# A change to a kernel

A Trainium2 kernel in Tile. Each change is traced through the code before it is run; then its result is given, and at the end why.

## The inputs

From the reference program:

~~~python
D_MODEL = 1024
BATCH = 1
SEQ = 1024
DEPTH = 1
CHUNK = 64
LEFT_CHUNKS = 8
BAND = (LEFT_CHUNKS + 1) * CHUNK
ATT_HEADS = 8
ATT_HEAD_DIM = 64
ATT_WIDTH = ATT_HEADS * ATT_HEAD_DIM
MAX_REL = 128
LRU_WIDTH = D_MODEL
LRU_BLOCKS = 16
LRU_BLOCK = LRU_WIDTH // LRU_BLOCKS
CONV_WIDTH = 4
LRU_C = 8.0
D_FF = 2816
N_SUB = 3
EPS = 1e-6
PROJ_SIZES = (ATT_WIDTH, ATT_WIDTH, ATT_WIDTH, LRU_WIDTH, LRU_WIDTH, D_MODEL, D_MODEL)
PROJ_WIDTH = sum(PROJ_SIZES)
kernel_name = "hybrid_chunked_attn_rglru_macaron_block"
_drawn_inputs = setup_inputs
def setup_inputs(seed: int = 0) -> dict:
    key = jax.random.key(seed)
    ks = jax.random.split(key, 24)
    L, D, F, W = DEPTH, D_MODEL, D_FF, LRU_WIDTH
    nrm = lambda k, shape, fan_in: jax.random.normal(k, shape, jnp.float32) * (fan_in ** -0.5)
    u = jax.random.uniform(ks[20], (L, W), jnp.float32, 0.9, 0.999)
    p = u ** (1.0 / LRU_C)
    lam = jnp.log(p) - jnp.log1p(-p)
    return {
        "x": jax.random.normal(ks[0], (BATCH, SEQ, D), jnp.float32),
        "c": jax.random.normal(ks[1], (BATCH, D), jnp.float32),
        "w_ada": nrm(ks[2], (L, D, N_SUB * 3 * D), D) * 0.5,
        "b_ada": 0.02 * jax.random.normal(ks[3], (L, N_SUB * 3 * D), jnp.float32),
        "norm_pre": 1.0 + 0.05 * jax.random.normal(ks[4], (L, N_SUB, D), jnp.float32),
        "norm_post": 1.0 + 0.05 * jax.random.normal(ks[5], (L, N_SUB, D), jnp.float32),
        "ffn1_w_gu": nrm(ks[6], (L, D, 2 * F), D),
        "ffn1_w_down": nrm(ks[7], (L, F, D), F),
        "w_in": nrm(ks[8], (L, D, PROJ_WIDTH), D),
        "rel_bias": 0.5 * jax.random.normal(ks[9], (L, ATT_HEADS, 2 * MAX_REL + 1), jnp.float32),
        "conv_w": nrm(ks[10], (L, CONV_WIDTH, W), CONV_WIDTH),
        "conv_b": 0.02 * jax.random.normal(ks[11], (L, W), jnp.float32),
        "lru_wa": nrm(ks[12], (L, LRU_BLOCKS, LRU_BLOCK, LRU_BLOCK), LRU_BLOCK),
        "lru_ba": 0.02 * jax.random.normal(ks[13], (L, W), jnp.float32),
        "lru_wx": nrm(ks[14], (L, LRU_BLOCKS, LRU_BLOCK, LRU_BLOCK), LRU_BLOCK),
        "lru_bx": 0.02 * jax.random.normal(ks[15], (L, W), jnp.float32),
        "lru_lambda": lam,
        "w_att_o": nrm(ks[16], (L, ATT_WIDTH, D), ATT_WIDTH),
        "w_rec_o": nrm(ks[17], (L, W, D), W),
        "w_out": nrm(ks[18], (L, D, D), D),
        "ffn2_w_gu": nrm(ks[19], (L, D, 2 * F), D),
        "ffn2_w_down": nrm(ks[21], (L, F, D), F),
    }
def setup_inputs(seed=0):
    import zlib
    import numpy as np
    out = dict(_drawn_inputs(seed))
    spreads = {}
    factors = {'norm_post': 3.156, 'rel_bias': 3.193, 'conv_b': 3.043, 'lru_ba': 26.935, 'lru_bx': 8.0}
    for name, (base, spread) in spreads.items():
        noise = np.random.default_rng([zlib.crc32(name.encode()), seed]).standard_normal(out[name].shape)
        drawn = base * np.exp(spread * noise) if base else spread * noise
        out[name] = __import__('jax').numpy.asarray(drawn.astype(out[name].dtype))
    for name, factor in factors.items():
        out[name] = (out[name] * factor).astype(out[name].dtype)
    return out
~~~

## The kernel

This version passes the check below. Parts that the changes do not touch are left out, as marked.

~~~python
from contextlib import ExitStack
from functools import partial
from types import SimpleNamespace
import concourse.bass as bass
import concourse.tile as tile
from concourse import mybir
from concourse.masks import make_identity
from concourse._compat import with_exitstack
F32 = mybir.dt.float32
F32R = mybir.dt.float32r
BF16 = mybir.dt.bfloat16
AF = mybir.ActivationFunctionType
ALU = mybir.AluOpType
PE_ENGINE = mybir.EngineType.PE
CORE_ENGINES = {PE_ENGINE, mybir.EngineType.DVE, mybir.EngineType.Activation, mybir.EngineType.Pool}
ALL_ENGINES = {
    mybir.EngineType.PE, mybir.EngineType.DVE, mybir.EngineType.Activation, mybir.EngineType.Pool, mybir.EngineType.SP
}
PSUM = bass.MemoryType.PSUM
DRAM = bass.MemoryType.DRAM
P = 128
S = 1024
D = 1024
KB = D // P
SB = S // P
DFF = 2816
NF = DFF // P
HEADS = 8
HD = 64
AW = 512
EPS = 1e-6
# ... lines 32 to 38 stand in the diff
GATES = (2, 0, 2, 4)
NORM_ACT = ()
DIRECT = {0: 4, 2: 3}
KEPT_FROM = 5
FIRST_HALF = (((0, 1), (), ()), ((2, 3), (0,), ()), ((), (1, 2), ()), ((), (3,), (0, 1)), ((), (), (2, 3)))
@with_exitstack
def kernel_body(
    ctx: ExitStack,
    tc: tile.TileContext,
    x, c, w_ada, b_ada, norm_pre, norm_post, ffn1_w_gu, ffn1_w_down, w_in, rel_rows,
    conv_w, conv_b, lru_wa, lru_ba, lru_wx, lru_bx, lru_lambda, w_att_o, w_rec_o,
    w_out, ffn2_w_gu, ffn2_w_down, out,
    upto: int = 3,
):
    nc = tc.nc
    x = x[0]
    out = out[0]
    w_ada = w_ada[0]
    w_in = w_in[0]
    cpool = ctx.enter_context(tc.tile_pool(name="cpool", bufs=1))
    hpool = ctx.enter_context(tc.tile_pool(name="hpool", bufs=16))
    wpool = ctx.enter_context(tc.tile_pool(name="wpool", bufs=4))
    pool = ctx.enter_context(tc.tile_pool(name="pool", bufs=1))
    dpool = ctx.enter_context(tc.tile_pool(name="dpool", bufs=1, space=DRAM))
    cnt = [0]
    tmp = [None]
    def nm(s):
        cnt[0] += 1
        return f"{s}_{cnt[0]}"
    def t4(name, dtype=F32, shape=(P, 1024)):
        return pool.tile(list(shape), dtype, tag="t4", bufs=22, name=nm(name))
    def tu(name, dtype=F32, shape=(P, 1024)):
        return tmp[0].tile(list(shape), dtype, tag="u", bufs=3, name=nm(name))
    def tv(name, shape=(P, 512)):
        return tmp[0].tile(list(shape), F32, tag="v", bufs=2, name=nm(name))
    def small(name, n=1):
        return cpool.tile([P, n], F32, tag=f"small{n}", bufs=12 if n == 1 else 2, name=nm(name))
    ident = cpool.tile([P, P], F32, name="ident")
    make_identity(nc, ident)
    ones_r = cpool.tile([P, P], F32R, name="ones_r")
    nc.vector.tensor_scalar(ones_r, ident, 0.0, 1.0, op0=ALU.mult, op1=ALU.add)
    ones = ones_r.bitcast(F32)
    nhalf = cpool.tile([P, 1], F32, name="nhalf")
    nc.vector.memset(nhalf, -0.5)
    ps = [None]
    nbank = [6]
    def bank(name):
        return ps[0].tile([P, 512], F32, tag="ps", bufs=nbank[0], name=nm(name))
# ... lines 87 to 90 left out
        return ps[0].tile([P, 512], F32, tag="tr", bufs=2, name=nm(name))
    colsA = cpool.tile([P, 104], F32, name="colsA")
    colsB = cpool.tile([P, 64], F32, name="colsB")
    def load_columns():
        rowsC = tu("rowsC", shape=(P, P))
        nc.scalar.dma_start(rowsC[0:8, :], c.rearrange("o (k p) -> (o k) p", p=P))
        rowsA = tu("rowsA", shape=(P, P))
# ... lines 98 to 109 left out
    def load_columns_b():
        rowsB = tu("rowsB", shape=(P, P))
# ... lines 112 to 121 left out
    def split(raw, hi, lo, eng=None):
        nc.scalar.copy(hi, raw)
        (eng or nc.vector).tensor_tensor(lo, raw, hi.bitcast(F32), op=ALU.subtract)
    def prep(src, shape, eng=None, spare=False):
        raw = wpool.tile(shape, F32, tag="raw", bufs=3, name=nm("raw"))
        nc.sync.dma_start(raw, src)
        if spare:
            hi, lo = t4("wh", F32R, shape), t4("wl", F32R, shape)
# ... lines 130 to 156 left out
    BANK = "needs a bank"
    def ada_acc(v, alloc):
        acc = alloc("acc")
        for k in range(KB):
            if raw_home[0] == "t4":
                raw = t4("rawa")
            elif raw_home[0] == "u":
                raw = tu("rawa")
            else:
                raw = wpool.tile([P, 1024], F32, tag="raw", bufs=3, name=nm("rawa"))
# ... lines 167 to 176 left out
    def ada_cols(v):
        acc = None
        for acc in ada_acc(v, tu):
# ... lines 180 to 187 left out
        sub, kind = divmod(v, 3)
        badd = colsA[:, 8 + v * 8 : 16 + v * 8]
        if kind == 0:
            nc.vector.tensor_tensor(scol[sub], pc[:, 0:KB], badd, op=ALU.add)
        else:
            sc = small("adat", KB)
            nc.vector.tensor_tensor(sc, pc[:, 0:KB], badd, op=ALU.add)
            nc.vector.scalar_tensor_tensor(
                acol[sub], sc, 1.0, colsA[:, 80 + sub * 8 : 88 + sub * 8], op0=ALU.add, op1=ALU.mult
# ... lines 197 to 200 left out
    class FirstModulation:
        def __init__(self, j0, n, per):
            self.j0, self.n, self.per, self.tiles = j0, n, per, []
        def load(self, q0=0, q1=None):
            width = self.n * P
            for q in range(q0, KB // self.per if q1 is None else q1):
                t = t4("rawa", shape=(P, self.per, 2, width))
# ... lines 208 to 239 left out
    gate_d = {sub: dpool.tile([P, D], F32, name=f"gate{sub}") for sub in (1, 2)}
    def load_gate(sub):
        gtile[sub] = tmp[0].tile([P, D], F32, tag="gate", bufs=1, name=nm("gate"))
        nc.sync.dma_start(gtile[sub], gate_d[sub])
    def ada_gate(sub, res_w, alloc=tu):
        v = sub * 3 + 2
# ... lines 246 to 250 left out
        gtile[sub] = g
        bb = tu("bb")
        nc.sync.dma_start(bb, brow(b_ada[0, v * D : (v + 1) * D]))
        for h in range(2):
            sl = slice(h * 512, (h + 1) * 512)
            ah, al = (tmp[0].tile([P, 512], F32R, tag="junk", bufs=2, name=nm("acch")) for _ in range(2))
            split(acc[:, sl], ah, al)
            yield BANK
            pg = trbank("pg")
            nc.tensor.matmul(pg, ones_r, ah, start=True, stop=False)
            nc.tensor.matmul(pg, ones_r, al, start=False, stop=True)
            nc.vector.tensor_tensor(g[:, sl], pg, bb[:, sl], op=ALU.add)
        bb2 = tu("bb2")
        nc.sync.dma_start(bb2, brow(norm_post[0, sub]))
        nc.vector.scalar_tensor_tensor(g, g, res_w, bb2, op0=ALU.mult, op1=ALU.mult)
        if sub in gate_d:
            nc.sync.dma_start(gate_d[sub], g)
        yield
    bgq = []
    at = [None]
    def bg(n=1, banks=True):
        for _ in range(n):
            while bgq and (banks or at[0] is not BANK):
                try:
                    at[0] = next(bgq[0])
                    break
                except StopIteration:
                    at[0] = None
                    bgq.pop(0)
    def bg_flush():
        while bgq:
            bg()
    def rstd_of(src, eps):
        junk = tmp[0].tile([P, D], BF16, tag="junk", bufs=2, name=nm("junk"))
        r = small("rstd")
        nc.scalar.activation(junk, src, AF.Square, scale=D ** -0.5, accum_out=r)
        nc.gpsimd.tensor_scalar(r, r, eps, None, op0=ALU.add)
        nc.gpsimd.tensor_tensor(r, r, nhalf, op=ALU.pow)
        return r
    def new_h():
        hh = [hpool.tile([P, S], F32R, tag="h", bufs=16, name=nm("hh")) for _ in range(KB)]
        hl = [hpool.tile([P, S], F32R, tag="h", bufs=16, name=nm("hl")) for _ in range(KB)]
        return hh, hl
    def lo_h(sh, k, h32, hh, hl, eng=None):
        sl = slice(sh * 512, (sh + 1) * 512)
        (eng or nc.vector).tensor_tensor(hl[k][:, sl], h32, hh[k][:, sl].bitcast(F32), op=ALU.subtract)
    whole_h = {}
    def evac_h(sub, sh, k, pt, hh, hl, on_act, with_lo=True, eng=None):
# ... lines 299 to 305 stand in the diff
            h32 = tv("h32")
        if on_act:
            nc.scalar.activation(h32, pt, AF.Identity, bias=sf, scale=sc)
        else:
            nc.vector.tensor_scalar(h32, pt, sc, sf, op0=ALU.mult, op1=ALU.add)
        if with_lo:
            lo_h(sh, k, h32, hh, hl, eng)
        return h32
    def make_h(sub, sh, xhs, hh, hl, ks=range(KB), on_act=(1, 0), eng=None):
        for k in ks:
            pt = trbank("pt")
            for i in range(4):
                nc.tensor.transpose(pt[:, i * P : (i + 1) * P], xhs[i][:, k * P : (k + 1) * P], ident)
            evac_h(sub, sh, k, pt, hh, hl, on_act[k % 2], eng=eng)
    class Epilogue:
        def __init__(self, sub, xin, xout, eps, make):
            self.sub, self.xin, self.xout, self.eps, self.make = sub, xin, xout, eps, make
            self.y, self.r, self.r2, self.xr = {}, {}, {}, {}
            self.ready, self.todo = [], []
        def fetch(self, sb, alloc=tu):
            if sb < SB and sb not in self.xr:
                self.xr[sb] = alloc("xr")
                nc.sync.dma_start(self.xr[sb], self.xin[sb * P : (sb + 1) * P, :])
        def push(self, sb, y):
            if sb == SB - 1:
                self.drain(2)
            if sb < LATE:
                self.update(sb - 1)
            self.put(sb, y)
            self.norm(sb - 3)
            if sb < LATE:
                self.square(sb - 1)
            else:
                self.norm(4)
            self.fetch(sb + 1, t4 if sb == SB - 2 else tu)
        def put(self, sb, y):
            self.fetch(sb)
            self.y[sb] = y
            self.r[sb] = rstd_of(y, self.eps)
            nc.vector.tensor_tensor(y, y, gtile[self.sub], op=ALU.mult)
        def update(self, sb):
            if sb not in self.r:
                return
            xr, y = self.xr[sb], self.y[sb]
            nc.vector.scalar_tensor_tensor(xr, y, self.r.pop(sb), xr, op0=ALU.mult, op1=ALU.add)
# ... lines 351 to 357 left out
        def norm(self, sb):
            if sb not in self.r2:
                return
            if sb in NORM_ACT:
                nc.scalar.activation(self.y[sb], self.xr[sb], AF.Copy, scale=self.r2.pop(sb))
            else:
                nc.vector.tensor_scalar(self.y[sb], self.xr[sb], self.r2.pop(sb), None, op0=ALU.mult)
            if sb % 4 == 3:
                self.ready += [(sb // 4, k) for k in range(KB)]
        def drain(self, n, **kw):
            for _ in range(min(n, len(self.ready))):
                half, k = self.ready.pop(0)
                self.make(half, [self.y[half * 4 + i] for i in range(4)], (k,), **kw)
        def finish(self, head, wait=HEAD_WAIT):
            for i, _ in enumerate(head):
                if i >= wait or (self.ready and self.ready[0][0] == 0):
                    self.drain(1)
                if i == 0:
                    for sb in (SB - 3, SB - 2, SB - 1):
                        self.update(sb)
                    self.norm(SB - 3)
                if i == 1:
                    self.square(SB - 3)
                    self.square(SB - 2)
                if i == 2:
                    self.square(SB - 1)
                    self.norm(SB - 3)
                if i == 3:
                    self.norm(SB - 2)
                if i == 5:
                    self.norm(SB - 1)
            self.drain(KB)
        def push_last(self, sb, y, pd):
            self.fetch(sb)
            xr = self.xr[sb]
            g = gtile[self.sub]
            sq = [small("sq"), small("sq")]
            halves = [slice(0, 512), slice(512, 1024)]
            junk = [tmp[0].tile([P, D], BF16, tag="junk", bufs=2, name=nm("junk")) for _ in range(2)]
# ... lines 397 to 409 left out
    def mm3(dst, w, kk, xhk, xlk, sh, first, last):
        sl = slice(sh * 512, (sh + 1) * 512)
        wh, wl = w
        nc.tensor.matmul(dst, wh[:, kk, :], xhk[:, sl], start=first, stop=False)
        nc.tensor.matmul(dst, wh[:, kk, :], xlk[:, sl], start=False, stop=False)
        nc.tensor.matmul(dst, wl[:, kk, :], xhk[:, sl], start=False, stop=last)
    def proj(w, xh, xl, shs=(0, 1), n=KB):
        dst = [bank("pj") for _ in shs]
        for k in range(n):
            for d, sh in zip(dst, shs):
                mm3(d, w, k, xh[k], xl[k], sh, k == 0, k == n - 1)
        return dst
    ORDER = (1, 2, 6, 5, 7, 3, 4)
    def ffn(sub, w_gu, w_down, hh, hl, xin, xout):
        w_gu, w_down = w_gu[0], w_down[0]
        act_d = dpool.tile([DFF, S], F32, name=f"act{sub}")
        act_s = dpool.tile([DFF, S], F32, name=f"acts{sub}")
        down_s = dpool.tile([DFF, D], F32, name=f"downs{sub}")
        direct = DIRECT[sub]
        h1, h2 = slice(0, 512), slice(512, 1024)
# ... lines 430 to 437 left out
        def load(fb, i):
            if fb >= NF or (fb, i) in wts or (fb, i) in raws:
                return
            spare = fb == 2 and sub == 0
            shape = [P, KB, P]
            if spare or fb > direct and i == 1:
                raw = t4("sr", F32, shape)
            elif fb == 1 and sub == 0:
                raw = tu("sr", F32, shape)
            else:
                raw = wpool.tile(shape, F32, tag="raw", bufs=3, name=nm("raw"))
# ... lines 449 to 451 left out
        def cut(fb, i):
            if (fb, i) not in raws:
                return
            raw, spare = raws.pop((fb, i))
            shape = [P, KB, P]
            if spare:
                hi, lo = t4("sh", F32R, shape), t4("sl", F32R, shape)
# ... lines 459 to 461 left out
            split(raw, hi, lo, nc.gpsimd if fb < direct and sub == 0 else nc.vector)
            wts[fb, i] = hi, lo
        def load_half(fb, i, half):
            shape = [P, KB, P]
            if half == 0:
                if fb == 2:
                    raw = t4("sr", F32, shape)
                elif fb == 1:
                    raw = tu("sr", F32, shape)
                else:
                    raw = wpool.tile(shape, F32, tag="raw", bufs=3, name=nm("raw"))
# ... lines 473 to 481 left out
        def cut_high(fb, i, half):
            raw, spare = raws[fb, i]
            shape = [P, KB, P]
            if half == 0:
                if spare:
                    wts[fb, i] = t4("sh", F32R, shape), t4("sl", F32R, shape)
                else:
                    wts[fb, i] = tuple(wpool.tile(shape, F32R, tag=t, bufs=4, name=nm(t)) for t in ("wh", "wl"))
            ks = slice(half * 4, half * 4 + 4)
            nc.scalar.copy(wts[fb, i][0][:, ks], raw[:, ks])
        def cut_low(fb, i, half):
            ks = slice(half * 4, half * 4 + 4)
            hi, lo = wts[fb, i]
            raw = raws[fb, i][0]
            nc.vector.tensor_tensor(lo[:, ks], raw[:, ks], hi[:, ks].bitcast(F32), op=ALU.subtract)
            if half == 1:
                raws.pop((fb, i))
        def part(fb, sh, k):
            for i in range(2):
                if k == 0:
                    acc[fb, sh, i] = bank("pj")
                mm3(acc[fb, sh, i], wts[fb, i], k, hh[k], hl[k], sh, k == 0, k == KB - 1)
        def high_first(fb, sh, k):
            sl = slice(sh * 512, (sh + 1) * 512)
            xh, xl = hh[k][:, sl], hl[k][:, sl]
            if k == 0:
                for i in range(2):
                    acc[fb, sh, i] = bank("pj")
            for m in (xh, xl):
                for i in range(2):
                    wh, wl = wts[fb, i]
                    for w in (wh, wl) if m is xh else (wh,):
                        nc.tensor.matmul(
                            acc[fb, sh, i], w[:, k, :], m, start=k == 0 and m is xh and w is wh, stop=k == KB - 1 and m is xl
                        )
        def finish(fb, sh, alloc=None):
            gate_mul(fb, sh, acc.pop((fb, sh, 0)), acc.pop((fb, sh, 1)), alloc or tv)
        def fetch_raw():
            for i in range(2):
                load(0, i)
            load(1, 0)
        def fetch(n):
            for fb in range(n):
                for i in range(2):
                    load(fb, i)
# ... lines 527 to 587 stand in the diff
            nc.vector.tensor_tensor(hl[kk][:, h2], dif[kk], hh[kk][:, h2].bitcast(F32), op=ALU.subtract)
        summing = sums()
        def sum_step(n=1):
            for _ in range(n):
                next(summing, None)
        def moving(i, kk):
            if i in (4, 5, 6):
                t = hs[i, kk]
                return t[:, 0], t[:, 1]
            k, sl = {1: (kk, h1), 2: (kk + 4, h1), 3: (kk + 4, h2), 7: (kk, h2)}[i]
            return hh[k][:, sl], hl[k][:, sl]
        mixed, first_sum = {}, {}
        first_of = [None]
        def mix(fb, i):
            if fb >= NF:
                return
            g, u = raws[fb, 0][0], raws[fb, 1][0]
            a, b, c, e = g[:, :4], g[:, 4:], u[:, :4], u[:, 4:]
            def pool(out, p, q, op):
                nc.gpsimd.tensor_tensor(out, p, q, op=op)
            if i == 1:
                s1 = first_sum[fb] = tv("wsum", shape=(P, 4, P))
                pool(s1, c, e, ALU.add)
                pool(c, a, c, ALU.subtract)
            s1 = first_sum[fb]
            src = {1: a, 2: b, 6: a, 5: s1, 7: c, 3: b, 4: e}[i]
            if i == 6:
                pool(a, s1, a, ALU.subtract)
            tag = ("wh", "wl")[ORDER.index(i) % 2]
            t = wpool.tile([P, 2, 4, P], F32R, tag=tag, bufs=4, name=nm("wm"))
            nc.scalar.copy(t[:, 0], src)
            nc.vector.tensor_tensor(t[:, 1], src, t[:, 0].bitcast(F32), op=ALU.subtract)
            if i == 6:
                pool(b, b, a, ALU.subtract)
            mixed[fb, i] = t
        def product(fb, i, dst, first, last):
            t = mixed.pop((fb, i))
            for kk in range(4):
                xh, xl = moving(i, kk)
                nc.tensor.matmul(dst, t[:, 0, kk, :], xh, start=first and kk == 0, stop=False, skip_group_check=True)
                nc.tensor.matmul(dst, t[:, 0, kk, :], xl, start=False, stop=False, skip_group_check=True)
                nc.tensor.matmul(dst, t[:, 1, kk, :], xh, start=False, stop=last and kk == 3, skip_group_check=True)
        def block(fb, after):
            act, uv, pp = t4("act"), (tu if sub == 2 else t4)("mixes"), tu("pp", shape=(P, 512))
            low, upp, u, v = act[:, h1], act[:, h2], uv[:, h1], uv[:, h2]
# ... lines 633 to 635 left out
            def run(i, dst, first):
                product(fb, i, dst, first, True)
# ... lines 638 to 642 left out
            nc.scalar.activation(low, u, AF.Silu)
# ... lines 644 to 649 left out
            nc.scalar.copy(pp, b3)
            after(5)
            run(7, chain, False)
            vec(pp, chain, pp)
            after(7)
            run(3, b3, False)
            vec(v, b3, v)
            nc.scalar.activation(upp, v, AF.Silu)
            vec(upp, upp, pp, ALU.mult)
            after(3)
            run(4, chain, False)
            vec(low, low, chain, ALU.mult)
            after(4)
            nc.sync.dma_start(act_d[fb * P : (fb + 1) * P, :], act)
            if fb % 2 == 0:
                first_of[0] = act
            elif fb - 1 >= direct:
                kept[fb - 1, fb] = first_of[0], act
        def head():
            for fb in range(2):
                for k in range(KB):
                    part(fb, 0, k)
                    yield
                finish(fb, 0)
            load(2, 0)
            load(2, 1)
            for k in range(KB):
                yield
                part(0, 1, k)
            finish(0, 1, tu)
            cut(2, 0)
            cut(2, 1)
            for k in range(KB):
                part(1, 1, k)
                sum_step()
            finish(1, 1, tu)
        def up_phase(started):
            for fb in range(started, direct):
                for i in range(2):
                    load(fb, i)
                    cut(fb, i)
            for i in range(2):
                load(direct, i)
            mixed_first = 0
            for fb in range(started, direct):
# ... lines 695 to 701 stand in the diff
            def first_needs():
                sum_step(100)
                for i in ORDER[:4]:
                    if (direct, i) not in mixed:
                        mix(direct, i)
                        yield
                for kk in range(4):
                    differences(kk)
                    yield
                for i in ORDER[4:]:
                    mix(direct, i)
                    yield
            needs = first_needs()
# ... lines 715 to 723 stand in the diff
            load(direct + 1, 0)
            load(direct + 1, 1)
            for fb in range(direct, NF):
                def after(i):
                    mix(fb + 1, i)
                    next(jobs, None)
                    if i == 3:
                        if next(early, BANK) is BANK and sub == 0:
                            raw_home[0] = "u"
                            bg(1)
                            raw_home[0] = "raw"
                    if fb == NF - 1 and i in ORDER[4:]:
                        units.fetch(ORDER[4:].index(i) + 1)
                ready[0] = fb
                block(fb, after)
                for i in range(2):
                    raws.pop((fb + 1, i), None)
                    load(fb + 2, i)
            ready[0] = NF
        PAIRS = NF // 2
        STREAM = (1, 2, 6, 5, 7, 3, 4)
        act_of = {1: (act_d, 0, 0), 2: (act_d, 1, 0), 4: (act_d, 1, 1), 6: (act_s, 0, 0),
                  7: (act_s, 0, 1), 3: (act_s, 1, 0), 5: (act_s, 1, 1)}
        down_of = {1: (w_down, 0, 0), 2: (w_down, 1, 0), 3: (w_down, 1, 1), 5: (down_s, 0, 0),
                   7: (down_s, 0, 1), 4: (down_s, 1, 0), 6: (down_s, 1, 1)}
        ready = [0]
        def rows(t, fb):
            return t[fb * P : (fb + 1) * P, :]
        kept = {}
        def pair_load(j, weights):
            if not weights and (2 * j, 2 * j + 1) in kept:
                return kept.pop((2 * j, 2 * j + 1))
            src = w_down if weights else act_d
            top, bot = t4("top"), t4("bot")
            nc.sync.dma_start(top, rows(src, 2 * j))
            nc.sync.dma_start(bot, rows(src, 2 * j + 1))
            return top, bot
        def pair_steps(j, weights, top, bot):
            t1, t2, b1, b2 = top[:, h1], top[:, h2], bot[:, h1], bot[:, h2]
            add, sub_ = ALU.add, ALU.subtract
            if weights:
                return (t1, t2, t1, sub_), (t2, b2, t2, sub_), (b2, b2, t1, sub_), (b1, b1, b2, sub_)
            return (b2, t2, b2, add), (t2, t1, t2, sub_), (t1, b2, t1, sub_), (b1, b1, t1, sub_)
        def all_sums():
            reload_ = [j for j in range(PAIRS) if 2 * j < direct]
# ... lines 769 to 773 left out
            def step(hurry=False):
                nonlocal n
                n += 1
                while ending and (hurry or ending[0][0] + 2 <= n):
                    _, dst, j, tiles = ending.pop(0)
                    for k in range(2):
                        nc.scalar.dma_start(rows(dst, 2 * j + k), tiles[k])
                if todo and not loaded and not ending:
                    loaded.append((*todo[0], *pair_load(*todo.pop(0))))
# ... lines 783 to 785 left out
            while todo or loaded or later:
                if later and ready[0] > 2 * later[0] + 1:
                    j = later.pop(0)
                    job = j, False, *pair_load(j, False)
                elif loaded:
                    job = loaded.pop()
# ... lines 792 to 802 left out
        class Units:
# ... lines 804 to 810 left out
            def load(self, n):
                while self.loaded < min(n, len(self.order)):
                    p, j = self.order[self.loaded]
                    if self.loaded % 2 and p in STREAM[:4]:
                        raw = t4("rawd", F32, (P, 2, 512))
                    else:
                        raw = wpool.tile([P, 2, 512], F32, tag="raw", bufs=3, name=nm("rawd"))
                    for o, (t, k, half) in enumerate((act_of[p], down_of[p])):
                        nc.sync.dma_start(raw[:, o], rows(t, 2 * j + k)[:, (h1, h2)[half]])
                    self.raws[p, j] = raw
                    self.loaded += 1
            def fetch(self, n):
                self.load(n)
                while self.n < min(n, len(self.order)):
                    p, j = self.order[self.n]
                    raw = self.raws.pop((p, j))
                    if p == STREAM[-1] and j >= KEPT_FROM:
                        hi, lo = t4("dh", F32R, (P, 2, 512)), t4("dl", F32R, (P, 2, 512))
# ... lines 829 to 833 left out
            def take(self, p, j, ahead):
# ... lines 835 to 837 left out
                return self.got.pop((p, j))
        units = Units()
        def down_phase(make, ahead):
            epi = Epilogue(sub, xin, xout, EPS, make)
            half = SB // 2
            tail = make is None
            def mm(dst, i, ops, first, last):
                hi, lo = ops
                tk = slice(i * P, (i + 1) * P)
                for n, (a_, w_) in enumerate(((hi, hi), (hi, lo), (lo, hi))):
                    nc.tensor.matmul(
                        dst, a_[:, 0, tk], w_[:, 1, :], start=first and n == 0, stop=last and n == 2,
# ... lines 850 to 852 left out
            def copy(sb, sl, src):
                if sb not in yacc:
                    yacc[sb] = t4("yacc")
# ... lines 856 to 858 left out
            reads = {
                1: ((copy, 0, h1),), 2: ((add, 0, h1),), 6: ((copy, 0, h2),),
                5: ((copy, half, h2), (add, 0, h2)), 7: ((add, half, h2),), 3: ((add, 0, h2),),
            }
            chain = [bank("px"), bank("px"), trbank("px"), trbank("px")]
            tr_home[0], raw_home[0] = "ps", "t4"
            for p in STREAM[:-1]:
                own = p in (1, 6, 7)
                dst = chain if own else [bank("pv") for _ in range(4)]
                for j in range(PAIRS):
                    ops = units.take(p, j, 3)
                    for i in range(half):
                        mm(dst[i], i, ops, j == 0 and p not in (6, 7), j == PAIRS - 1)
                    next(jobs, None)
                    bg(1, own)
                    if p == 3 and j % 2 == 1:
                        n = (0, 1, 2, 3, SB - 1)[j // 2]
                        epi.fetch(n, tu if n < 3 else t4)
                if p == 2:
                    for _ in jobs:
# ... lines 879 to 882 left out
                for op, sb0, sl in reads[p]:
                    for i in range(half):
                        op(sb0 + i, sl, dst[i])
# ... lines 886 to 902 left out
            for i in range(half):
# ... lines 904 to 914 left out
                copy(sb, h1, chain[i])
# ... lines 916 to 925 left out
            if ahead:
                epi.finish(ahead.head(), L_WAIT)
# ... lines 928 to 931 left out
        return SimpleNamespace(
            run=run, load=load, cut=cut, load_half=load_half, cut_half=cut_half, cut_low=cut_low, high_first=high_first, cut_high=cut_high, part=part, finish=finish, sum_step=sum_step,
# ... lines 934 to 937 left out
    def lru_constants():
# ... lines 939 to 941 left out
        ax, ee, den, s_, s2, pl = (col(n) for n in ("ax", "ee", "den", "s", "s2", "pl"))
# ... lines 943 to 952 left out
        v.tensor_tensor(s2, s_, s_, op=ALU.mult)
        v.tensor_scalar(pl, s2, 1.0 / 15, 1.0 / 13, op0=ALU.mult, op1=ALU.add)
        for q in (11, 9, 7, 5, 3, 1):
            v.tensor_tensor(pl, pl, s2, op=ALU.mult)
# ... lines 957 to 970 left out
    def lru_phase(hh, hl, tail):
        rec_h, rec_l = [], []
        def gate_w(b):
            raw = wpool.tile([P, 2, P], F32, tag="raw", bufs=3, name=nm("rawg"))
# ... lines 975 to 982 left out
        def xr_part(b, sh, pj, st):
            sl = slice(sh * 512, (sh + 1) * 512)
            if sh == 0:
                st["xr"], st["xc"] = tu("xr"), t4("xc")
# ... lines 987 to 991 left out
        def conv(b, st):
# ... lines 993 to 999 left out
            for sh in range(2):
# ... lines 1001 to 1004 left out
                nc.vector.tensor_tensor(l, xc[:, sl], h.bitcast(F32), op=ALU.subtract)
                st["xh"].append(h)
                st["xl"].append(l)
        def yr_part(b, sh, pj, st):
            sl = slice(sh * 512, (sh + 1) * 512)
            if sh == 0:
                st["y"] = t4("y") if b < 2 else tmp[0].tile([P, S], F32, tag="gate", bufs=1, name=nm("y"))
            nc.scalar.copy(st["y"][:, sl], pj)
            if sh == 1:
                st["g"] = tu("g")
# ... lines 1015 to 1020 left out
        def gates(b, st, wts):
            wh, wl = wts
            tr, ti = t4("tr"), t4("ti")
            for sh in range(2):
                sl = slice(sh * 512, (sh + 1) * 512)
                for i, (dst, bias) in enumerate(((tr, lru["ha"]), (ti, lru["hx"]))):
                    pg = trbank("pgate") if i == 0 else bank("pgate")
                    mm3(pg, (wh, wl), i, st["xh"][sh], st["xl"][sh], 0, True, True)
                    nc.scalar.activation(dst[:, sl], pg, AF.Tanh, bias=bias[:, b : b + 1], scale=0.5)
            st["tr"], st["ti"] = tr, ti
        def scan(b, st):
            tr, ti = st["tr"], st["ti"]
            cp, cm = lru["cp"][:, b : b + 1], lru["cm"][:, b : b + 1]
            a, q = t4("a"), t4("q")
# ... lines 1035 to 1043 left out
            rh, rl = t4("rh", F32R), t4("rl", F32R)
            nc.scalar.copy(rh, a)
            nc.vector.tensor_tensor(rl, a, rh.bitcast(F32), op=ALU.subtract)
            rec_h.append(rh)
            rec_l.append(rl)
        st = [dict() for _ in range(KB)]
# ... lines 1050 to 1060 left out
        def head():
            for b in range(2):
                d = [bank("pj"), bank("pj")]
                for k in range(KB):
                    for i, kind in enumerate("xy"):
                        mm3(d[i], wts.got[kind, b], k, hh[k], hl[k], 0, k == 0, k == KB - 1)
# ... lines 1067 to 1069 left out
        def rest():
            for kind, part in (("x", xr_part), ("y", yr_part)):
                (pj,) = proj(wts.got[kind, 0], hh, hl, (1,))
                part(0, 1, pj, st[0])
            conv(0, st[0])
            for b in range(KB):
                n = b + 1
                shs = (1,) if n == 1 else (0, 1)
                if n < KB:
                    for sh, pj in zip(shs, proj(wts["x", n], hh, hl, shs)):
# ... lines 1080 to 1082 left out
                if n < KB:
                    for sh, pj in zip(shs, proj(wts["y", n], hh, hl, shs)):
# ... lines 1085 to 1098 left out
    def rec_out_phase(hh, hl, rec_h, rec_l, wts, part):
        def gate(n):
            tg = tu("tg")
            for sh, pj in enumerate(proj(wts["gr", n], hh, hl)):
# ... lines 1103 to 1117 left out
    def att_phase(hh, hl, wts0, tg_dram, n_ga):
# ... lines 1119 to 1125 left out
        ):
# ... lines 1127 to 1157 left out
            def pproj(w, sh):
# ... lines 1159 to 1161 left out
                for k in range(KB):
                    for i, (a, b) in enumerate(((wh, hh), (wh, hl), (wl, hh))):
# ... lines 1164 to 1169 left out
            def qk(p, out_t):
                src = wts0 if p == 0 else wts
                q0, q1 = t4("q0", F32R), t4("q1", F32R)
                sc = HD ** -0.5
                for sh in range(2):
# ... lines 1175 to 1178 left out
                    nc.vector.scalar_tensor_tensor(
                        q0[up, sl], pj[lo_], sc, q0[lo_, sl].bitcast(F32), op0=ALU.mult, op1=ALU.subtract
                    )
                    nc.vector.scalar_tensor_tensor(
                        q1[lo_, sl], pj[up], sc, q1[up, sl].bitcast(F32), op0=ALU.mult, op1=ALU.subtract
                    )
                    yield 1.0
                kt = [[t4("k0h", F32R), t4("k0l", F32R)], [t4("k1h", F32R), t4("k1l", F32R)]]
                for sh in range(2):
                    sl = slice(sh * 512, (sh + 1) * 512)
                    pj = yield from pproj(src["k", p], sh)
                    for h, own in enumerate((lo_, up)):
# ... lines 1191 to 1193 left out
                        nc.vector.tensor_tensor(kl[own, sl], pj[own], kh[own, sl].bitcast(F32), op=ALU.subtract)
# ... lines 1195 to 1197 left out
            def vproj(half, out_t):
                vt = []
                for sp in range(4):
                    pv = bank("pv")
                    for j in range(2):
                        tk = slice((2 * sp + j) * P, (2 * sp + j + 1) * P)
                        dst = pv[:, j * 256 : (j + 1) * 256]
                        for k in range(KB):
                            wh, wl = wts["v", half, k // 4]
                            kk = k % 4
                            for i, (a, b) in enumerate(((hh, wh), (hh, wl), (hl, wh))):
                                nc.tensor.matmul(
                                    dst, a[k][:, tk], b[:, kk, :], start=k == 0 and i == 0, stop=k == KB - 1 and i == 2
                                )
                                yield 0.5
                    t = t4("vt", F32R)
# ... lines 1214 to 1216 left out
                    nc.vector.tensor_tensor(t5[:, :, 1:3, :], src, t5[:, :, 0::3, :].bitcast(F32), op=ALU.subtract)
# ... lines 1218 to 1276 left out
            def probs_t(u, pe):
# ... lines 1278 to 1286 left out
                nc.vector.tensor_tensor(lo, src, hi.bitcast(F32), op=ALU.subtract)
                return tt
            def values(u, tt):
# ... lines 1290 to 1293 left out
                if p not in atts:
                    atts[p] = (t4("atth", F32R), t4("attl", F32R))
                pv = pvs[0]
                dst = pv[:, qb % 2, :, :].rearrange("p a n -> p (a n)")
                for i in range(nk):
                    nc.tensor.matmul(
                        dst, vslice(p, h, kb0 + i), tt[:, i, :, :].rearrange("p a n -> p (a n)"),
                        start=i == 0, stop=i == nk - 1,
                    )
                if qb % 2 == 1:
# ... lines 1304 to 1312 left out
                    nc.vector.tensor_tensor(al[own, cols], of[own], ah[own, cols].bitcast(F32), op=ALU.subtract)
# ... lines 1314 to 1321 left out
            def weight_of(p):
                return sum({"qk": 96.0, "v": 96.0, "ga": 48.0}[k] for k, _ in plan[p])
            with tc.manual_schedule(engines={PE_ENGINE}):
                load_bias(0)
                for _ in qk(0, qkt):
                    pass
                pe_next = scores(units[0])
                for _ in vproj(0, vts):
# ... lines 1330 to 1332 left out
                def fill(share):
                    nonlocal gen, credit
                    credit += share
                    while gen is not None and credit > 0:
                        try:
                            credit -= next(gen)
# ... lines 1339 to 1373 left out
    def merge_phase(hh, hl, att_h, att_l, tg_dram, n_ga, part):
# ... lines 1375 to 1386 left out
        def gate(n):
            tg = tu("tga")
            if n < n_ga:
                nc.sync.dma_start(tg, tg_dram[n * P : (n + 1) * P, :])
            else:
                for sh, pj in enumerate(proj(wts["ga", n], hh, hl)):
# ... lines 1393 to 1395 left out
        for i, n in enumerate(order):
            tg = nxt
            pr = tu("part")
# ... lines 1399 to 1406 left out
            h, l = t4("mh", F32R), t4("ml", F32R)
            nc.scalar.copy(h, tg)
            nc.vector.tensor_tensor(l, tg, h.bitcast(F32), op=ALU.subtract)
            mh[n], ml[n] = h, l
        return mh, ml
    def out_phase(mh, ml, xin, xout, make, ahead):
# ... lines 1413 to 1422 left out
        def mm(dst, sb, w, kp):
            wh, wl = w
            tk = slice(sb * P, (sb + 1) * P)
            for t in range(2):
                k = kp * 2 + t
                nc.tensor.matmul(dst, mh[k][:, tk], wh[:, t, :], start=k == 0, stop=False)
                nc.tensor.matmul(dst, mh[k][:, tk], wl[:, t, :], start=False, stop=False)
                nc.tensor.matmul(dst, ml[k][:, tk], wh[:, t, :], start=False, stop=k == KB - 1)
        def put(sb, dh, po):
            if dh == 0:
                ys[sb] = t4("y")
            nc.scalar.copy(ys[sb][:, dh * 512 : (dh + 1) * 512], po)
        def group(sh, dh, between):
            po = [bank("po") for _ in range(4)]
# ... lines 1437 to 1445 left out
        with tc.manual_schedule(engines=CORE_ENGINES):
# ... lines 1447 to 1470 left out
            epi.finish(ahead.head(), HEAD_WAIT)
# ... lines 1472 to 1477 left out
    def startup(f1, hh, hl):
# ... lines 1479 to 1481 left out
        def load_x(sbs):
            for sb in sbs:
                xt[sb] = t4("x0")
# ... lines 1485 to 1503 left out
        def h_act(sh, k, on_act=True):
            return evac_h(0, sh, k, tp.pop((sh, k)), hh, hl, on_act, False)
        def h_lo(sh, k, h32):
            lo_h(sh, k, h32, hh, hl)
        def h_all(sh, k, on_act=True):
# ... lines 1509 to 1522 left out
        def setting(st, j):
            st.set(cols.pop((st, j)), j, j + 1)
        s0, s1, s2, s3 = stages
# ... lines 1526 to 1528 left out
        s1.load(0, 2)
        load_w(0, (2,))
        s1.load(2, 4)
# ... lines 1532 to 1539 left out
        def warming(sb, n):
            for _ in range(n):
# ... lines 1542 to 1563 left out
        s2.load()
# ... lines 1565 to 1567 left out
        s1.sum(0, 1)
# ... lines 1569 to 1572 left out
        s1.sum(1, KB, ch(0))
        columns(s1, 0)
        trans(0, 2)
        s1.sum(1, 2, ch(1))
        setting(s1, 0)
        h = h_act(0, 2)
        s1.sum(2, 5, ch(1))
        h_lo(0, 2, h)
        s1.sum(5, KB, ch(1))
        f1.high_first(0, 0, 2)
        f1.part(1, 0, 2)
        columns(s1, 1)
# ... lines 1585 to 1587 left out
        s2.sum(0, 1)
        setting(s1, 1)
        h = h_act(0, 3)
        s2.sum(1, 3)
# ... lines 1592 to 1595 left out
        s2.sum(3, 6)
        s2.sum(6, KB, ch(0))
        f1.part(2, 0, 3)
        columns(s2, 0)
        trans(0, 4)
        for fb in range(3):
# ... lines 1602 to 1604 left out
        setting(s2, 0)
        h = h_act(0, 4)
        f1.cut_low(0, 1, 1)
        s2.sum(6, KB, ch(1))
        h_lo(0, 4, h)
        f1.high_first(0, 0, 4)
        columns(s2, 1)
# ... lines 1612 to 1615 left out
        setting(s2, 1)
# ... lines 1617 to 1624 left out
        f1.high_first(0, 0, 5)
        f1.part(1, 0, 5)
        mean_x(5)
        mean_x(6)
        f1.part(2, 0, 5)
        columns(s3, 0)
        trans(0, 6)
        setting(s3, 0)
        h = h_act(0, 6)
        s3.sum(6, KB, ch(1))
        h_lo(0, 6, h)
        mean_x(7)
        f1.load(3, 0)
        f1.high_first(0, 0, 6)
        columns(s3, 1)
        trans(0, 7)
        setting(s3, 1)
        h_all(0, 7)
        norm_x(4)
        norm_x(5, True)
        f1.part(1, 0, 6)
        f1.part(2, 0, 6)
        f1.load(3, 1)
        skew_bias_rows()
        norm_x(6)
        norm_x(7, True)
        f1.part(0, 0, 7)
        f1.part(1, 0, 7)
        trans(1, 0)
        h_all(1, 0)
        f1.part(2, 0, 7)
        trans(1, 1)
        f1.finish(0, 0, tu)
        h_lo(1, 1, h_act(1, 1, True))
        trans(1, 2)
        for k in range(KB):
            f1.part(0, 1, k)
            if k + 2 < KB:
                h_lo(1, k + 2, h_act(1, k + 2, k % 2 == 0))
            if k < 2:
                f1.finish(k + 1, 0, tu)
            if k + 3 < KB:
                trans(1, k + 3)
        f1.finish(0, 1)
        for fb in (1, 2):
            for k in range(KB):
                f1.part(fb, 1, k)
                f1.sum_step()
            f1.finish(fb, 1)
    x1 = dpool.tile([S, D], F32, name="x1")
    x2 = dpool.tile([S, D], F32, name="x2")
    early = mixer_constants()
    with tc.tile_pool(name="psA", bufs=1, space=PSUM) as psA, tc.tile_pool(name="tmpA", bufs=1) as tmpA:
        ps[0], tmp[0] = psA, tmpA
        with tc.manual_schedule(engines=ALL_ENGINES):
            hh, hl = new_h()
            f1 = ffn(0, ffn1_w_gu, ffn1_w_down, hh, hl, x, out if upto == 1 else x1)
            startup(f1, hh, hl)
        bgq.extend([ada_gate(0, 0.5), ada_cols(3), ada_cols(4)])
        if upto == 1:
            f1.run(None, None, 3)
            return
        nxt = new_h()
        lru_run = lru_phase(*nxt, rec_specs())
        f1.run(lambda sh, xhs, ks, **kw: make_h(1, sh, xhs, *nxt, ks, **kw), lru_run, 3)
        hh, hl = nxt
        rec_h, rec_l, wts = lru_run.rest()
        part = dpool.tile([D, S], F32, name="part")
        tg_dram = dpool.tile([D, S], F32, name="tg_dram")
        bgq.extend([ada_cols(6), ada_cols(7), ada_gate(1, 1.0), ada_gate(2, 0.5)])
        rec_out_phase(hh, hl, rec_h, rec_l, wts, part)
    n_ga = sum(GATES)
    att_h, att_l = att_phase(hh, hl, wts, tg_dram, n_ga)
    with tc.tile_pool(name="psB", bufs=1, space=PSUM) as psB, tc.tile_pool(name="tmpC", bufs=1) as tmpC:
        ps[0], tmp[0] = psB, tmpC
        nbank[0] = 6
        load_gate(1)
        mh, ml = merge_phase(hh, hl, att_h, att_l, tg_dram, n_ga, part)
        nxt = new_h()
        f2 = ffn(2, ffn2_w_gu, ffn2_w_down, *nxt, x2, out)
        out_phase(mh, ml, x1, x2, lambda sh, xhs, ks: make_h(2, sh, xhs, *nxt, ks), f2)
        load_gate(2)
        f2.run(None, None, 2)
_INS = ['x', 'c', 'w_ada', 'b_ada', 'norm_pre', 'norm_post', 'ffn1_w_gu', 'ffn1_w_down', 'w_in', 'rel_rows',
        'conv_w', 'conv_b', 'lru_wa', 'lru_ba', 'lru_wx', 'lru_bx', 'lru_lambda', 'w_att_o', 'w_rec_o',
        'w_out', 'ffn2_w_gu', 'ffn2_w_down']
_OUTS = [((1, 1024, 1024), 'float32')]
def _layout(inputs):
    import numpy as _np
    d = {k: _np.ascontiguousarray(v) for k, v in inputs.items()}
    rb = d.pop("rel_bias")[0]
    far = _np.repeat(rb[:, 256:257], 512, axis=1)
    d["rel_rows"] = _np.ascontiguousarray(_np.concatenate([far, rb[:, 255:0:-1]], axis=1))
    return d
def kernel(**inputs):
    import concourse.bacc as _bacc
    import concourse.tile as _tile
# ... lines 1722 to 1739 left out
~~~

## The check

Each version is built for the chip and then run in the instruction-level simulator with its race detector on. The run must end, and the outputs must be finite and agree with the reference within bounds. A version can fail by a data race, a semaphore race, a deadlock, NaN or inf, wrong values, a read of memory that it has not written, or a refusal by the build. The simulator fills memory that was never written with NaN and refuses most reads of bytes that still belong to an earlier tile. Tile gives a tile its slot at its first write; tiles of one tag take their slots in the order in which the code first writes them, while other ready work may be reordered; a deadlock over slots is found when the kernel is built.

## Change 1, to the kernel above

~~~diff
--- before.py
+++ after.py
@@ -32,7 +32,6 @@
 NEG = -1e30
 HEAD_WAIT = 13
 LATE = 6
-FIRST_NEEDS = (1,) * 8
 L_WAIT = 11
 SHARE = (3, 4, 4, 5, 5)
 LEFT = 40.0
@@ -299,7 +298,7 @@
         sl = slice(sh * 512, (sh + 1) * 512)
         sc, sf = acol[sub][:, k : k + 1], scol[sub][:, k : k + 1]
         nc.scalar.activation(hh[k][:, sl], pt, AF.Identity, bias=sf, scale=sc)
-        if sub == 2 and sh == 1:
+        if sub != 1 and sh == 1:
             whole_h[k] = t4("whole")
             h32 = whole_h[k][:, sl]
         else:
@@ -527,61 +526,31 @@
                     cut(fb, i)
         hs, dif = {}, {}
         def sums():
-            recon = {}
-            def whole(kk):
-                if kk < 4:
-                    recon[kk] = top, bot = t4("top"), t4("bot")
-                    for dst, k in ((top, kk), (bot, kk + 4)):
-                        nc.gpsimd.tensor_tensor(dst, hh[k].bitcast(F32), hl[k].bitcast(F32), op=ALU.add)
             def high(i, kk, s32):
                 hs[i, kk] = t4("hs", F32R, (P, 2, 512))
                 nc.scalar.copy(hs[i, kk][:, 0], s32)
             def low(i, kk, s32):
                 t = hs[i, kk]
                 nc.vector.tensor_tensor(t[:, 1], s32, t[:, 0].bitcast(F32), op=ALU.subtract)
-            if sub == 2:
-                for kk in range(4):
-                    top, bot = whole_h.pop(kk), whole_h.pop(kk + 4)
-                    w_, x_, y_, z_ = top[:, h1], top[:, h2], bot[:, h1], bot[:, h2]
-                    s1, s2 = tv("hsum"), tv("hsum")
-                    for dst, k in ((w_, kk), (y_, kk + 4)):
-                        nc.vector.tensor_tensor(dst, hh[k][:, h1].bitcast(F32), hl[k][:, h1].bitcast(F32), op=ALU.add)
-                    nc.vector.tensor_tensor(s1, x_, w_, op=ALU.subtract)
-                    high(5, kk, s1)
-                    yield
-                    nc.vector.tensor_tensor(s2, z_, s1, op=ALU.subtract)
-                    high(6, kk, s2)
-                    nc.vector.tensor_tensor(z_, z_, x_, op=ALU.subtract)
-                    dif[kk] = z_
-                    nc.vector.tensor_tensor(y_, y_, s2, op=ALU.subtract)
-                    high(4, kk, y_)
-                    yield
-                    low(5, kk, s1)
-                    low(6, kk, s2)
-                    low(4, kk, y_)
-                    yield
-                return
-            whole(0)
-            yield
             for kk in range(4):
-                top, bot = recon.pop(kk)
+                top, bot = whole_h.pop(kk), whole_h.pop(kk + 4)
                 w_, x_, y_, z_ = top[:, h1], top[:, h2], bot[:, h1], bot[:, h2]
                 s1, s2 = tv("hsum"), tv("hsum")
+                for dst, k in ((w_, kk), (y_, kk + 4)):
+                    nc.vector.tensor_tensor(dst, hh[k][:, h1].bitcast(F32), hl[k][:, h1].bitcast(F32), op=ALU.add)
                 nc.vector.tensor_tensor(s1, x_, w_, op=ALU.subtract)
                 high(5, kk, s1)
-                whole(kk + 1)
+                yield
                 nc.vector.tensor_tensor(s2, z_, s1, op=ALU.subtract)
                 high(6, kk, s2)
-                yield
-                low(5, kk, s1)
+                nc.vector.tensor_tensor(z_, z_, x_, op=ALU.subtract)
+                dif[kk] = z_
                 nc.vector.tensor_tensor(y_, y_, s2, op=ALU.subtract)
                 high(4, kk, y_)
                 yield
+                low(5, kk, s1)
                 low(6, kk, s2)
-                nc.vector.tensor_tensor(z_, z_, x_, op=ALU.subtract)
-                yield
                 low(4, kk, y_)
-                dif[kk] = z_
                 yield
         def differences(kk):
             nc.scalar.copy(hh[kk][:, h2], dif[kk])
@@ -695,7 +664,7 @@
                 for k in range(KB):
                     part(fb, 0, k)
                     sum_step()
-                    if sub == 2 and k > 2 and mixed_first < 4:
+                    if k > 2 and mixed_first < 4:
                         mix(direct, ORDER[mixed_first])
                         mixed_first += 1
                 finish(fb, 0)
@@ -715,9 +684,8 @@
             for fb in range(started, direct):
                 for k in range(KB):
                     part(fb, 1, k)
-                    if fb == direct - 1 and k < (4 if sub == 2 else len(FIRST_NEEDS)):
-                        for _ in range(FIRST_NEEDS[k]):
-                            next(needs)
+                    if fb == direct - 1 and k < 4:
+                        next(needs)
                 finish(fb, 1)
             for _ in needs:
                 pass
~~~

### Trace

1. Hunks in order.
 - Constants: `FIRST_NEEDS` goes.
 - `evac_h`: `sub == 2 and sh == 1` becomes `sub != 1 and sh == 1`, so `sub` 0 now takes a `t4("whole")` tile (tag `t4`, 22 slots) instead of `tv("h32")` (tag `v`, 2 slots).
 - `sums()`: `recon`, `whole` and the GpSimd adds go; `sub` 0 runs the former `sub == 2` body. It touches tags `t4` and `v`, halves `h1`/`h2`, and the yield positions.
 - `up_phase`, first loop: `mix(direct, ...)` also runs for `sub` 0 (tags `raw`, `wh`, `wl`, and `v` for `wsum`).
 - `up_phase`, second loop: one `next(needs)` for each k below 4, for both subs.

2. `FIRST_NEEDS`. The printed uses are the definition and the loop, and both change. No printed line still names it.

3. Are all eight `whole_h` keys written before the pops? In `startup`, half 1 is made by `h_all(1, 0)`, `h_lo(1, 1, h_act(1, 1, True))`, then `h_lo(1, k + 2, ...)` for k = 0..5, which gives 2..7. All of this precedes the first `f1.sum_step()`, in the loop `for fb in (1, 2)`. Each `evac_h` writes `whole_h[k][:, 512:1024]` through ScalarE or VectorE. The h1 halves are written by `nc.vector.tensor_tensor(dst, hh[k][:, h1]..., hl[k][:, h1]...)` before `s1` reads `w_`. `sub` 0 empties the dict before `sub` 2 fills it. No unwritten read arises.

4. Values. `x_` and `z_` are now the unsplit h of half 1 and `w_`, `y_` are hi plus lo. The forms s1 = x - w, s2 = z - s1, y - s2 and z - x are the removed ones. `z_` is overwritten only after `s2` has read it. The algebra holds.

5. Slots of `t4`. When `whole` 0 is written, `x0` tiles 0..3 have had their last printed use in `trans(0, 7)`; `x0` 4..7, four `sh`/`sl` tiles of block 2 and up to eight wholes make 16. In `sums` the tops are freed one per kk, while three `hs` tiles and one retained bot are added. At kk = 3: 12 `hs`, 4 bots, 1 top, and 4 weights make 21 of 22. The removed code reached the same 17 plus 4. Hidden allocations in `startup` cannot be counted, but no printed line exceeds 22.

6. Slots of `v`. `tv` has `bufs=2`, and `s1, s2 = tv("hsum"), tv("hsum")` takes both. Where do the yields fall against other users of `v`? Steps of the new generator:
 - step 1: kk 0, write s1, `high(5)`
 - step 2: s2, `high(6)`, z, y, `high(4)`
 - step 3: `low(5, kk, s1)`, `low(6, kk, s2)`, `low(4)`
 - steps 4 to 6: kk 1
 - step 7: kk 2, s1
 - step 8: kk 2, s2, `high(4)`
 - step 9: kk 2, the lows.
 
 In `startup`, the fb = 1 trip is eight `f1.part(fb, 1, k)` and eight `f1.sum_step()`, then `f1.finish(fb, 1)`. So exactly eight steps precede `finish(1, 1)`. At that point s1 and s2 of kk 2 are both written and both still have reads ahead, in step 9, after `f1.part(2, 1, 0)`.

7. Does `finish(1, 1)` need a `v` slot? `finish` is `gate_mul(fb, sh, acc.pop(...), acc.pop(...), alloc or tv)`, and no `alloc` is given, so it is `tv`. The body of `gate_mul` is left out; it receives the allocator as its last argument, so its temporary is a third `v` tile. Its first write needs s1 or s2 released. The release of s1 depends on `low(5, 2, s1)` and that of s2 on `low(6, 2, s2)`, both VectorE instructions written after `finish(1, 1)`.

8. Could the lows run ahead of it? `startup` sits in `with tc.manual_schedule(engines=ALL_ENGINES)`, which holds each engine to the written order. The gate's product reads the matmul results in PSUM, and the Trainium skill (PSUM) says GpSimd cannot touch PSUM, so its work falls to ScalarE and VectorE. If the SiLU on ScalarE fills the `v` tile and VectorE multiplies by it, as the later `block` does, the SiLU waits for a VectorE low and that low stands behind the multiply, which waits for the SiLU. If VectorE itself first writes the `v` tile, it waits on its own later instruction. Only an all-ScalarE gate would avoid the VectorE half of the cycle. The tag's first-write order gives no way round: the third tile must be first written before kk 3's `hsum` tiles, while kk 2's hold both slots.

9. Did the removed generator meet this? Its step 1 was `whole(0)`; each kk then took four steps: s1 and s2 together, `low(5)`, `low(6)`, `low(4)`. Step 6 is s1/s2 of kk 1, step 7 `low(5)`, step 8 `low(6)`. After eight steps both `hsum` tiles of kk 1 had been read for the last time, so `finish(1, 1)` found two free slots. The `sub` 2 path, whose body is now shared, also runs eight steps in `head` before its finish, but there the line is `finish(1, 1, tu)`: it takes the `u` tag. The call in `startup` still takes `v`. The suspicion stands.

10. Remaining places: `mix` in the first loop. `started` is 3 and `direct` 4 for `sub` 0, so block 3 runs with mixes of block 4 at k = 3..6, `ORDER[:4]` = 1, 2, 6, 5. Their `wm` tiles take 2 `wh` and 2 `wl`; block 3's pair takes 2 and 2, so each tag is at 4 of 4. `load(direct, i)` precedes the loop, so `raws[4, 0]` and `raws[4, 1]` exist. `wsum` takes one `v` slot, last read by mix 5 at k = 6, before `finish(3, 0)`. The sums have ended by step 12 or 13 of the 16 in `startup`, so `sum_step` there competes for nothing.

11. `next(needs)` for k below 4. The four mixes are in `mixed`, so each call yields after `differences(kk)` with kk = k. `part(3, 1, k)` has already read `hh[k][:, h2]` and `hl[k][:, h2]`, and later trips read only larger k, so the overwrite follows its last reader in the written order. The remaining three mixes run in `for _ in needs`, after block 3's weights are used. This closes.

12. Weighing. Coverage of `whole_h`, values, `t4`, `wh`/`wl` and the early `differences` close. The fault that remains is the `v` tag in `startup`: two `hsum` tiles of kk 2 held across `finish(1, 1)`, which asks for a third of two slots, with the releasing reads behind it on VectorE. It follows from the step count and the fixed order, on every schedule allowed there; only the unseen body of `gate_mul` tempers it. The forecast is a slot deadlock, found at build.

Verdict before the run: it deadlocks (chance of passing: 7 in 100).

### Result

The version deadlocked.

~~~text
DeadlockException: Deadlock detected!
Tile raw_216_1258 (needed by I-1259, InstDMACopy from kernel.py::449) is waiting for a slot of tag 'raw' of pool 'wpool' (bufs=3); all of that tag's slots are held by raw_179_962, raw_180_964, raw_195_1108.
Tile a32_150_857 (needed by I-858, InstActivation from kernel.py::434) is waiting for a slot of tag 'v' of pool 'tmpA' (bufs=2); all of that tag's slots are held by hsum_145_837, hsum_146_838.
Tile pj_189_1037 (needed by I-1038, InstMatmult from kernel.py::412) is waiting for a slot of tag 'ps' of pool 'psA' (bufs=6); all of that tag's slots are held by pj_133_759, pj_134_763, pj_151_861, pj_152_865, pj_181_966, pj_182_970.
If the tiles on a line above must be live at the same time, raise bufs= for their tag or give some of them another tag.
  line 1703, in kernel: with _tile.TileContext(nc) as tc:
~~~

## Trying a fix

Steps 6 to 8 found it: `a32_150_857`, needed by activation I-858, waits on tag `v` (bufs=3 is `raw`, bufs=2 is `v`), held by `hsum_145_837` and `hsum_146_838`. The `raw` and `ps` waits likely follow. Naming `tu` in `startup` takes this temporary off `v`, as `head` does.

~~~diff
--- before.py
+++ after.py
@@ -1639,5 +1639,5 @@
                 f1.part(fb, 1, k)
                 f1.sum_step()
-            f1.finish(fb, 1)
+            f1.finish(fb, 1, tu)
     x1 = dpool.tile([S, D], F32, name="x1")
     x2 = dpool.tile([S, D], F32, name="x2")
~~~

The gate temporary no longer needs `v`, so the lows of kk 2 can follow `finish(1, 1)` and release both `hsum` tiles. Tag `u` has three slots, and `startup` already finishes half 0 of all three blocks through `tu`; no printed holder of `u` is stuck there. The values do not change. The remaining risks are left-out users of `u`, and `t4`, counted at 21 of 22 at kk 3, which the first deadlock could have hidden. Chance of passing: 87 in 100.

The patched version passed the check.

The run confirms that moving the gate's temporary to `u` removes the deadlock, and that neither `u` nor `t4` runs short; the patched version was not run on a chip. This cures the fault and keeps the whole change. The fb = 2 finish also moves to `u`, which the count does not require, since the sums have ended by then. No other printed `finish` call needs the same change: in `head` the calls `finish(0, 1, tu)` and `finish(1, 1, tu)` already pass `tu`, `finish(fb, 0)` there and `finish(0, 1)` in `startup` come before the first `sum_step`, and the calls in `up_phase` come after the sums have ended.

## Why change 1 failed

Tiles of one tag get their slots in the written order, and a slot frees only after its tile's last use. A tile that finds every slot of its tag held can wait for such a last use, unless that use itself stands behind work that waits for the new tile. Here `tc.manual_schedule(engines=ALL_ENGINES)` fixes the order on each engine, so the lows of kk 2 cannot move ahead of VectorE work of `finish(1, 1)` that needs the gate's temporary.

Before the change the same `finish` line was protected by the old generator's step count. After eight steps both `hsum` tiles of kk 1 had been read by `low(5)` and `low(6)`, and those of kk 2 were not yet begun.

On a chip. The build stops while the instructions are being ordered, so no program exists and nothing reaches a chip.

The trace in hindsight. Steps 6 to 8 decided it, and step 9's recount of the old generator and its note that `head` already passes `tu` both hold against the code.

Step 5 errs in "three `hs` tiles and one retained bot are added": the bot is already one of the eight `whole` tiles, so each kk adds three `hs` and frees one top. The stated peak is one too high: the last top is read for the last time in z - x, ahead of `high(4)`, so it is 8 + 12 - 4 = 16, plus 4 weights, 20.

Steps 7 and 8 rested on the left-out `gate_mul`. The result settles that its temporary takes a `v` slot and is first written by an activation; the VectorE multiply behind it remains likely. Step 5's unseen `t4` users are settled too: the patched version, which changes only the tag of the gate's temporary, asks for the same `t4` tiles and passes. No second fault showed.

To carry over. When the yields of a generator stepped between other work move, count which trip it is in at each later allocation from a tag that it uses. Where its live tiles leave no slot free there, check that the last uses that would free one do not stand, in a fixed engine order, behind work that waits for the new tile.
